# A change to a kernel

A Trainium2 kernel in Tile. Each change is traced through the code before it is run; then its result is given, and at the end why.

## The inputs

From the reference program:

~~~python
D_MODEL = 1024
BATCH = 1
SEQ = 256
DEPTH = 1
CHUNK = 64
HEAD_DIM = 64
FOX_HEADS = 8
HGRN_HEADS = 8
FOX_WIDTH = FOX_HEADS * HEAD_DIM
HGRN_WIDTH = HGRN_HEADS * HEAD_DIM
N_BRANCHES = 2
Q_BLOCK = 128
N_EXPERTS = 16
N_GROUPS = 4
EXPERTS_PER_GROUP = N_EXPERTS // N_GROUPS
TOP_K = 2
D_EXPERT = D_MODEL
MOE_BLOCK = 512
LN_EPS = 1e-5
RMS_EPS = 1e-6
MASK_VALUE = -1e30
ALPHA = (2 * DEPTH) ** 0.25
BETA = (8 * DEPTH) ** -0.25
IN_SIZES = (FOX_WIDTH, FOX_WIDTH, FOX_WIDTH, FOX_HEADS, HGRN_WIDTH, HGRN_WIDTH, HGRN_WIDTH, HGRN_WIDTH, N_BRANCHES * D_MODEL)
N_IN = sum(IN_SIZES)
VALUE_SLOTS = (2, 6)
FOX_F_SLOT = 3
kernel_name = 'hybrid_fox_hgrn2_grouped_moe_deepnorm'
_drawn_inputs = setup_inputs
def setup_inputs(seed: int = 0) -> dict:
    key = jax.random.key(seed)
    ks = jax.random.split(key, 24)
    nrm = jax.random.normal
    f32 = jnp.float32
    col_scale = jnp.concatenate([jnp.full((s,), BETA if i in VALUE_SLOTS else 1.0, f32) for i, s in enumerate(IN_SIZES)])
    fox_f_off = sum(IN_SIZES[:FOX_F_SLOT])
    b_in = 0.02 * nrm(ks[4], (DEPTH, N_IN), f32)
    b_in = b_in.at[:, fox_f_off:fox_f_off + FOX_HEADS].add(jnp.linspace(1.0, 4.0, FOX_HEADS))
    return {
        'x': nrm(ks[0], (BATCH, SEQ, D_MODEL), f32),
        'ln_in_g': 1.0 + 0.02 * nrm(ks[1], (D_MODEL,), f32),
        'ln_in_b': 0.02 * nrm(ks[2], (D_MODEL,), f32),
        'w_in': nrm(ks[3], (DEPTH, D_MODEL, N_IN), f32) * D_MODEL ** -0.5 * col_scale,
        'b_in': b_in,
        'w_fox_branch': nrm(ks[5], (DEPTH, FOX_WIDTH, D_MODEL), f32) * FOX_WIDTH ** -0.5 * BETA,
        'hgrn_lb_logits': 0.1 * nrm(ks[6], (DEPTH, HGRN_WIDTH), f32),
        'hgrn_norm_g': 1.0 + 0.02 * nrm(ks[7], (DEPTH, HGRN_WIDTH), f32),
        'w_hgrn_branch': nrm(ks[8], (DEPTH, HGRN_WIDTH, D_MODEL), f32) * HGRN_WIDTH ** -0.5 * BETA,
        'w_mix_out': nrm(ks[9], (DEPTH, D_MODEL, D_MODEL), f32) * D_MODEL ** -0.5 * BETA,
        'b_mix_out': 0.02 * nrm(ks[10], (DEPTH, D_MODEL), f32),
        'ln1_g': 1.0 + 0.02 * nrm(ks[11], (DEPTH, D_MODEL), f32),
        'ln1_b': 0.02 * nrm(ks[12], (DEPTH, D_MODEL), f32),
        'router_w': nrm(ks[13], (D_MODEL, N_EXPERTS), f32) * D_MODEL ** -0.5,
        'router_b': 0.01 * nrm(ks[14], (N_EXPERTS,), f32),
        'expert_w1': nrm(ks[15], (DEPTH, N_EXPERTS, D_MODEL, D_EXPERT), f32) * D_MODEL ** -0.5,
        'expert_w3': nrm(ks[16], (DEPTH, N_EXPERTS, D_MODEL, D_EXPERT), f32) * D_MODEL ** -0.5 * BETA,
        'expert_w2': nrm(ks[17], (DEPTH, N_EXPERTS, D_EXPERT, D_MODEL), f32) * D_EXPERT ** -0.5 * BETA,
        'ln2_g': 1.0 + 0.02 * nrm(ks[18], (DEPTH, D_MODEL), f32),
        'ln2_b': 0.02 * nrm(ks[19], (DEPTH, D_MODEL), f32),
    }
def setup_inputs(seed=0):
    import zlib
    import numpy as np
    out = dict(_drawn_inputs(seed))
    spreads = {}
    factors = {'hgrn_norm_g': 22.971,
     'ln2_g': 24.3,
     'ln2_b': 23.848,
     'b_mix_out': 2.724,
     'router_b': 2.692}
    for name, (base, spread) in spreads.items():
        noise = np.random.default_rng([zlib.crc32(name.encode()), seed]).standard_normal(out[name].shape)
        drawn = base * np.exp(spread * noise) if base else spread * noise
        out[name] = __import__('jax').numpy.asarray(drawn.astype(out[name].dtype))
    for name, factor in factors.items():
        out[name] = (out[name] * factor).astype(out[name].dtype)
    return out
~~~

## The kernel

This version passes the check below. Parts that the changes do not touch are left out, as marked.

~~~python
from contextlib import ExitStack
import numpy as np
import concourse.bass as bass
import concourse.tile as tile
from concourse import mybir
from concourse._compat import with_exitstack
F32 = mybir.dt.float32
F32R = mybir.dt.float32r
I32 = mybir.dt.int32
AF = mybir.ActivationFunctionType
OP = mybir.AluOpType
AX = mybir.AxisListType.X
ET = mybir.EngineType
PSUM = bass.MemoryType.PSUM
T, D, NE, S = 256, 1024, 16, 64
LN_EPS, RMS_EPS = 1e-5, 1e-6
ALPHA = 2.0 ** 0.25
NEG = 1e30
SAFE = 40.0
LAST = NE - 2
_C = {}
_n = 0
# ... lines 23 to 27 left out
NC_COLS, NC_FIRST = _n, _C["id"][1]
_R = {}
# ... lines 30 to 34 left out
NR_COLS = _n
@with_exitstack
def trunk(ctx: ExitStack, tc: tile.TileContext, x, cst_d, rows_d, wf, we, lvl_d, out):
    nc = tc.nc
    V, A, G, PE = nc.vector, nc.scalar, nc.gpsimd, nc.tensor
    def pool(name, bufs=1, **kw):
        return tc.alloc_tile_pool(name=name, bufs=bufs, **kw)
    def rows_bc(name, width=None):
        a, b = _R[name]
        b = a + width if width else b
        return bass.AP(tensor=rows_d.tensor, offset=rows_d.offset + a, ap=[[0, 128], [1, b - a]])
    const = ctx.enter_context(tc.tile_pool(name="const", bufs=1))
    X = ctx.enter_context(tc.tile_pool(name="x", bufs=1))
    HI = ctx.enter_context(tc.tile_pool(name="hi", bufs=4))
    ring = ctx.enter_context(tc.tile_pool(name="ring", bufs=3))
    EA = ctx.enter_context(tc.tile_pool(name="ea", bufs=1))
    E0 = ctx.enter_context(tc.tile_pool(name="e0", bufs=4))
    GP = tc.alloc_tile_pool(name="gp", bufs=1)
    P2 = tc.alloc_tile_pool(name="p2", bufs=1)
    P1 = ctx.enter_context(tc.tile_pool(name="p1", bufs=4, side="right"))
    PB = tc.alloc_tile_pool(name="pb", bufs=1, side="right")
    ps = ctx.enter_context(tc.tile_pool(name="ps", bufs=1, space=PSUM))
    ctx.enter_context(tc.manual_schedule(engines={ET.PE, ET.Activation, ET.DVE, ET.Pool}))
    def bank(tag, shape, name=None):
        return ps.tile(shape, F32, name=name or tag, tag=tag, bufs={"g": 4, "s": 2, "o": 2}[tag])
    xraw = X.tile([128, 2, D], F32, name="raw")
    cst = const.tile([128, NC_COLS], F32, name="cst")
    fr = {}
    def load_front(i, a=0, b=4096):
        if i not in fr:
            fr[i] = ring.tile([128, 4096], F32, name="w", tag="w")
        nc.sync.dma_start(fr[i][:, a:b], wf[i, :, a:b])
    for c in (slice(0, 512), slice(512, 1024)):
        nc.sync.dma_start(xraw[:, 0, c], x[0:128, c])
    nc.sync.dma_start(cst[:, 0:NC_FIRST], cst_d[:, 0:NC_FIRST])
# ... lines 70 to 75 left out
    rbc = PB.tile([128, 2072], F32, name="rbc")
    nc.sync.dma_start(rbc, rows_bc("bhi", 2072))
    inr = [GP.tile([128, D], F32, name=f"in_{n}", tag=t) for n, t in (("ing", "a"), ("inb", "b"), ("bmix", "c"))]
# ... lines 79 to 82 left out
    def C(name):
        a, b = _C[name]
        return cst[:, a:b]
    def RB(name):
        a, b = _R[name]
        return rbc[:, a:b]
# ... lines 89 to 91 left out
    eps_in = const.tile([128, 2], F32, name="eps")
    sm = const.tile([128, 96], F32, name="sm")
    hst = [P2.tile([128, 384], F32, name=f"hst{i}") for i in range(2)]
# ... lines 95 to 100 left out
    def warm(n, w):
        for _ in range(n):
            PE.matmul(wp[:, 0:w], hst[0][:, 0:128], hst[0][:, 0:w], start=True, stop=True)
    warm(11, 128)
    def mvs(tt):
        return sm[:, 48 + 2 * tt:50 + 2 * tt]
    def stats(tt, c, src, n=256):
        V.bn_stats(sm[:, 24 * tt + 6 * c:24 * tt + 6 * c + 6], src)
    def ln_scale(tt, n):
        mv = mvs(tt)
        V.bn_aggr(mv, sm[:, 24 * tt:24 * tt + 6 * n])
        A.activation(mv[:, 1:2], mv[:, 1:2], AF.Sqrt, bias=eps_in[:, 0:1])
        V.reciprocal(mv[:, 1:2], mv[:, 1:2])
        return mv
    KIND = ["tm", "fm", "fm", "tm", "fm", "fm", "tm", "fm", "fm", "fm", "fm", "f4", "f4", "tm", "tm"]
    split = {}
    NU = 8 * len(KIND)
    def on_pool(u):
        return u in (0, 1, 2) or 24 <= u < 56 and u % 2 == 1 or u >= 56 and u % 4 == 3
    def prep(u):
        if u >= NU:
            return
        c = u % 8
        src = fr[u // 8][c // 2][:, c % 2 * 512:c % 2 * 512 + 512] if u >= NU - 8 else fr[u // 8][:, c * 512:c * 512 + 512]
        hi = HI.tile([128, 512], F32R, name="hi", tag="hi")
        lo = HI.tile([128, 512], F32R, name="lo", tag="lo")
        if u in (28, 30):
            V.tensor_copy(hi, src)
        else:
            A.copy(hi, src)
        (G if on_pool(u) else V).tensor_sub(lo, src, hi.bitcast(F32))
        split[u] = hi, lo
    tmp = {}
    evac = {}
    done = []
    def mm(u, tts=(0, 1)):
        i, c = u // 8, u % 8
        hi, lo = split[u]
        rh, rl = operands[i]()
        if KIND[i] == "tm":
            for tt in tts:
                if c == 0:
                    tmp[tt] = ([(bank("g", [128, 256]), 0), (bank("o", [128, 256]), 256)] if i == 14 and tt == 1
                               else [(bank("g", [128, 512]), 0)])
                t = slice(tt * 128, (tt + 1) * 128)
                for p, a in tmp[tt]:
                    b = a + 512 // len(tmp[tt])
                    PE.matmul(p, rh(c)[:, t], hi[:, a:b], start=c == 0, stop=False, skip_group_check=True)
                    PE.matmul(p, rh(c)[:, t], lo[:, a:b], start=False, stop=False, skip_group_check=True)
                    PE.matmul(p, rl(c)[:, t], hi[:, a:b], start=False, stop=c == 7, skip_group_check=True)
                if c == 7:
                    done.append((i, tt, [p for p, _ in tmp[tt]]))
            return
        nk = 8 if KIND[i] == "fm" else 4
        k0 = 4 * (c % 2) if nk == 8 else 0
        if k0 == 0:
            tmp["p"] = bank("g", [128, T])
        p = tmp["p"]
        for kk in range(4):
            k, w = k0 + kk, slice(kk * 128, (kk + 1) * 128)
            PE.matmul(p, hi[:, w], rh(k), start=k == 0, stop=False)
            PE.matmul(p, hi[:, w], rl(k), start=False, stop=False)
            PE.matmul(p, lo[:, w], rh(k), start=False, stop=k == nk - 1)
        if k0 + 4 == nk:
            done.append((i, c // 2 if nk == 8 else c, p))
    def halves(name):
        t = [X.tile([128, 2, 2, T], F32R, name=name, tag="w", bufs=4) for _ in range(4)]
        return [lambda k, i=i: t[k // 2][:, i, k % 2, :] for i in range(2)], t
    xp, xt4 = halves("xp")
    def x_stats(tt):
        for h in range(2):
            stats(tt, h, xraw[:, tt, h * 512:(h + 1) * 512])
    def x_norm(tt, h):
        mv = mvs(tt)
        c = slice(h * 512, (h + 1) * 512)
        V.tensor_scalar(xraw[:, tt, c], xraw[:, tt, c], mv[:, 0:1], mv[:, 1:2], op0=OP.subtract, op1=OP.mult)
    xq = {}
    def x_turn(tt, j):
        p = bank("gggo"[j] if tt == 0 else "gsog"[j], [128, 2, 128])
        for i in range(2):
            k = 2 * j + i
            PE.transpose(p[:, i, :], xraw[:, tt, k * 128:(k + 1) * 128], ident)
        xq[tt, j] = p
    def x_affine(tt, j):
        p = xq[tt, j]
        if j == 0:
            xq["t", tt] = P2.tile([128, 8, 128], F32, name="xt", tag="hk" if tt else "lf")
        xt = xq["t", tt][:, 2 * j:2 * j + 2, :]
        for i in range(2):
            k = slice(2 * j + i, 2 * j + i + 1)
            if j % 2 == 0:
                V.tensor_scalar(xt[:, i, :], p[:, i, :], C("ing")[:, k], C("inb")[:, k], op0=OP.mult, op1=OP.add)
            else:
                A.activation(xt[:, i, :], p[:, i, :], AF.Identity, bias=C("inb")[:, k], scale=C("ing")[:, k])
        xq[tt, j] = xt
    def x_hi(tt, j):
        A.copy(xt4[j][:, 0, :, tt * 128:(tt + 1) * 128], xq[tt, j])
    def x_lo(tt, j):
        t = slice(tt * 128, (tt + 1) * 128)
        (G if j == 3 or (tt, j) == (1, 1) else V).tensor_sub(xt4[j][:, 1, :, t], xq[tt, j],
                                                             xt4[j][:, 0, :, t].bitcast(F32))
    operands = {i: (lambda: xp) for i in range(11)}
    def x_parts(tt, j):
        x_affine(tt, j)
        x_hi(tt, j)
        x_lo(tt, j)
# ... lines 207 to 215 left out
    warm(2, 128)
    prep(0)
    prep(1)
    x_affine(0, 0)
    x_affine(0, 1)
# ... lines 221 to 227 left out
    mm(1, (0,))
    prep(2)
    A.activation(mvs(1)[:, 1:2], mvs(1)[:, 1:2], AF.Sqrt, bias=eps_in[:, 0:1])
    V.reciprocal(mvs(1)[:, 1:2], mvs(1)[:, 1:2])
    x_norm(1, 0)
    prep(3)
    x_turn(1, 0)
    x_turn(1, 1)
    mm(2, (0,))
    mm(3, (0,))
    x_affine(1, 0)
    x_norm(1, 1)
    x_affine(1, 1)
    x_hi(1, 0)
    x_hi(1, 1)
    x_lo(1, 0)
    x_lo(1, 1)
    mm(0, (1,))
    x_turn(1, 2)
    x_turn(1, 3)
    mm(1, (1,))
    x_affine(0, 2)
    x_hi(0, 2)
    x_lo(0, 2)
    mm(2, (1,))
    prep(4)
    x_affine(1, 2)
    x_hi(1, 2)
    x_lo(1, 2)
    mm(3, (1,))
    prep(5)
    x_parts(0, 3)
    prep(6)
    x_parts(1, 3)
    prep(7)
    gA, bA, bM = inr
    resid = [lambda: (G.tensor_scalar(bA, bA, ALPHA, 0.0, op0=OP.mult, op1=OP.add),
                      G.tensor_scalar(gA, gA, ALPHA, 0.0, op0=OP.mult, op1=OP.add)),
             lambda: G.tensor_add(bA, bA, bM)]
    for tt in range(2):
        resid.append(lambda tt=tt: G.tensor_mul(xraw[:, tt, :], xraw[:, tt, :], gA))
        resid.append(lambda tt=tt: G.tensor_add(xraw[:, tt, :], xraw[:, tt, :], bA))
    lbt = const.tile([128, 20], F32, name="lbt")
    lb, omlb = lbt[:, 0:4], lbt[:, 4:8]
    nbhf = lbt[:, 8:12]
    e0, e1 = lbt[:, 12:16], lbt[:, 16:20]
    Ur = PB.tile([128, 256], F32R, name="ur")
    rst = P2.tile([128, T], F32, name="rst")
    def small():
        V.tensor_tensor(e0, C("lb"), C("lb"), op=OP.subtract)
        A.activation(e1, e0, AF.Sigmoid, scale=-1.0)
        A.activation(e0, e0, AF.Sigmoid)
        V.reciprocal(e1, e1)
        V.tensor_mul(e0, e0, e1)
        V.reciprocal(e1, e0)
        V.tensor_mul(e0, e0, e1)
        V.tensor_tensor(lb, e0, e0, op=OP.subtract)
        V.tensor_scalar(omlb, lb, -1.0, 1.0, op0=OP.mult, op1=OP.add)
        V.tensor_scalar(nbhf, C("bhf"), -1.0, None, op0=OP.mult)
    def small2():
        G.memset(rst, 1.0)
        for c in range(4):
            G.memset(rst[:, 64 * c:64 * c + 1], 0.0)
    def small4():
        late["wff"] = wff = P2.tile([128, 8, 32], F32, name="wff", tag="st", bufs=4)
        G.memset(wff, 0.0)
        G.tensor_copy(wff[:, :, 0:8], C("wff").rearrange("p (k c) -> p k c", c=8))
    def small3():
        V.tensor_copy(Ur, U)
    def p4(dt=F32, shape=(128, 4, T)):
        return P1.tile(list(shape), dt, name="p4", tag="p4")
    hv = GP.tile([128, 2, 512], F32, name="hv")
    lf = P2.tile([128, 4, T], F32, name="lf")
    hk = P2.tile([128, 4, T], F32, name="hk")
    hqt = P2.tile([128, 4, T], F32, name="hqt")
    qT = p4()
    kT = p4()
    vt = PB.tile([128, 2, 512], F32, name="vt")
    late = {}
    oH = {}
    oF = {}
    def ev_hv(tt, p):
        V.tensor_add(hv[:, tt, :], p[0], RB("bhi"))
    def ev_hf(b, p):
        A.activation(lf[:, b, :], p, AF.Sigmoid, bias=C("bhf")[:, b:b + 1])
        A.activation(hk[:, b, :], p, AF.Sigmoid, bias=nbhf[:, b:b + 1], scale=-1.0)
        V.tensor_scalar(lf[:, b, :], lf[:, b, :], omlb[:, b:b + 1], lb[:, b:b + 1], op0=OP.mult, op1=OP.add)
        V.tensor_scalar(hk[:, b, :], hk[:, b, :], omlb[:, b:b + 1], None, op0=OP.mult)
    def ev_hq(b, p):
        A.activation(hqt[:, b, :], p, AF.Sigmoid, bias=C("bhq")[:, b:b + 1])
        V.scalar_tensor_tensor(hqt[:, b, :], p, C("bhq")[:, b:b + 1], hqt[:, b, :], op0=OP.add, op1=OP.mult)
    def ev_hg(tt, p):
        if tt == 0:
            late["hgs"] = GP.tile([128, 2, 512], F32, name="hgs", tag="a")
        V.tensor_add(late["hgs"][:, tt, :], p[0], RB("bhg"))
    def hg_gate(tt):
        h = late["hgs"]
        s = P2.tile([128, 512], F32, name="sg", tag="st", bufs=4)
        A.activation(s, h[:, tt, :], AF.Sigmoid)
        G.tensor_mul(h[:, tt, :], h[:, tt, :], RB("ng"))
        G.tensor_mul(h[:, tt, :], h[:, tt, :], s)
    def ev_q(b, p):
        V.tensor_scalar(qT[:, b, :], p, C("bq")[:, b:b + 1], -0.125, op0=OP.add, op1=OP.mult)
    def ev_k(b, p):
        A.activation(kT[:, b, :], p, AF.Identity, bias=C("bk")[:, b:b + 1])
    def ev_v(tt, p):
        V.tensor_add(vt[:, tt, :], p[0], RB("bv"))
    def chunks(t):
        return t.rearrange("p (c s) -> p c s", s=64)
    rms = const.tile([128, 16], F32, name="rms")
    hrg = const.tile([128, 36], F32, name="hrg")
    hfl = const.tile([1, 1], I32, name="hfl")
    def hgrn_general(oh):
        lv = [P2.tile([128, 3, 128], F32, name="lv", tag="st", bufs=4) for _ in range(2)]
        for i in range(2):
            G.dma_start(lv[i], lvl_d[:, 3 * i:3 * i + 3, :])
        for j in range(4):
            B = P2.tile([128, T], F32, name="B", tag="b", bufs=2)
# ... lines 346 to 349 left out
            def scores(q, k, put):
                for hh in range(2):
                    r = slice(64 * hh, 64 * hh + 64)
                    p = bank("s", [128, 256])
                    for i in range(2):
                        c = slice(128 * i, 128 * i + 128)
                        PE.matmul(p[:, c], k[r, c], q[r, c], start=True, stop=True)
                    put(sts[hh], p)
            def masked(m):
                def put(st, p):
                    for i in range(2):
                        V.copy_predicated(st[:, 256 * i:256 * i + 128], m.bitcast(I32),
                                          p[:, 128 * i:128 * i + 128])
                return put
            scores(hqt[:, j, :], hk[:, j, :], masked(ident))
            for i in range(6):
                m = 1 << i
                q = P2.tile([128, T], F32, name="qp", bufs=2)
                k = P2.tile([128, T], F32, name="kp", bufs=2)
                dd = P2.tile([128, T], F32, name="Dd", bufs=2)
# ... lines 370 to 372 left out
                V.tensor_scalar(q, dd, 0.0, None, op0=OP.min)
                V.tensor_scalar(k, dd, 0.0, None, op0=OP.max)
                A.activation(q, q, AF.Exp)
                A.activation(k, k, AF.Exp, scale=-1.0)
# ... lines 377 to 379 left out
            q = P2.tile([128, T], F32, name="qp", bufs=2)
            k = P2.tile([128, T], F32, name="kp", bufs=2)
            dd = P2.tile([128, T], F32, name="Dd", bufs=2)
# ... lines 383 to 387 left out
            def put64(st, p):
                for i in range(2):
                    V.tensor_copy(st[0:64, 256 * i + 64:256 * i + 128], p[0:64, 128 * i + 64:128 * i + 128])
            scores(q, k, put64)
            q = P2.tile([128, T], F32, name="qp", bufs=2)
            k = P2.tile([128, T], F32, name="kp", bufs=2)
# ... lines 394 to 400 left out
            V.tensor_mul(k[:, 0:128], k[:, 0:128], hk[:, j, 0:128])
            for hh in range(2):
                r = slice(64 * hh, 64 * hh + 64)
                st = sts[hh]
                p = bank("s", [128, 128])
                PE.matmul(p, k[r, 0:128], q[r, 128:256], start=True, stop=True)
                V.tensor_copy(st[:, 128:256], p)
                h = 2 * j + hh
                hs = slice(64 * h, 64 * h + 64)
                PE.matmul(oh[0][:, hs], st[:, 0:128], hv[:, 0, hs], start=True, stop=True)
                PE.matmul(oh[1][:, hs], st[:, 128:256], hv[:, 0, hs], start=True, stop=False)
                PE.matmul(oh[1][:, hs], st[:, 256:384], hv[:, 1, hs], start=False, stop=True)
    d3 = lambda t: t.rearrange("p (b s) -> p b s", s=128)[:, 0:3:2, :]
    H = {}
    def h_ln(js):
        for j in js:
            A.activation(lf[:, j, :], lf[:, j, :], AF.Ln)
    def h_exps(j):
        B = P2.tile([128, T], F32, name="B", tag="b", bufs=2)
        Dd = P2.tile([128, T], F32, name="Dd", bufs=2)
        qp = P2.tile([128, T], F32, name="qp", bufs=2)
        kp = P2.tile([128, T], F32, name="kp", bufs=2)
        ex = P2.tile([128, 6], F32, name="ex", bufs=2)
# ... lines 424 to 427 left out
        V.tensor_tensor(chunks(Dd), Bc, r[:, :, None].to_broadcast([128, 4, 64]), op=OP.subtract)
        V.tensor_scalar(Dd, Dd, SAFE, -SAFE, op0=OP.min, op1=OP.max)
        A.activation(qp, Dd, AF.Exp)
        A.activation(kp, Dd, AF.Exp, scale=-1.0)
        V.tensor_add(ex[:, 0:2], r[:, 0:3:2], r[:, 1:4:2])
        V.scalar_tensor_tensor(ex[:, 2:6:3], r[:, 1:3], 2.0, r[:, 0:4:3], op0=OP.mult, op1=OP.add)
        V.tensor_copy(ex[:, 3:5], r[:, 1:3])
        A.activation(ex, ex, AF.Exp)
        H[j] = qp, kp, ex
    def h_mul(j):
        qp, kp, ex = H[j]
        qx = P2.tile([128, 4, 64], F32, name="qx", bufs=2)
        kx = P2.tile([128, 2, 64], F32, name="kx", bufs=2)
        V.tensor_mul(qp, qp, hqt[:, j, :])
        V.tensor_mul(kp, kp, hk[:, j, :])
        eb = lambda a: ex[:, a:a + 2][:, :, None].to_broadcast([128, 2, 64])
        V.tensor_tensor(qx[:, 0:2, :], chunks(qp)[:, 1:4:2, :], eb(0), op=OP.mult)
        V.tensor_tensor(qx[:, 2:4, :], chunks(qp)[:, 2:4, :], eb(4), op=OP.mult)
        V.tensor_tensor(kx, chunks(kp)[:, 0:2, :], eb(2), op=OP.mult)
        H[j] = qp, kp, qx, kx
    def h_scores(h):
        j, hh = h // 2, h % 2
        qp, kp, qx, kx = H[j]
        r = slice(64 * hh, 64 * hh + 64)
        p = bank("s", [128, 384])
        for i in range(2):
            PE.matmul(p[:, 256 * i:256 * i + 128], kp[r, 128 * i:128 * i + 128],
                      qp[r, 128 * i:128 * i + 128], start=True, stop=True)
            PE.matmul(p[0:64, 256 * i + 64:256 * i + 128], kp[r, 128 * i:128 * i + 64],
                      qx[r, i, :], start=True, stop=True)
        PE.matmul(p[:, 128:256], kx[r], qx[r, 2:4, :], start=True, stop=True)
        H["s", h] = p
    def h_mask(h):
        p, st = H.pop(("s", h)), hst[h % 2]
        V.copy_predicated(d3(st), tri.bitcast(I32)[:, None, :].to_broadcast([128, 2, 128]), d3(p))
        A.copy(st[:, 128:256], p[:, 128:256])
    def transposed(p, val, sts, j):
        hs = [slice(64 * (2 * j + hh), 64 * (2 * j + hh) + 64) for hh in range(2)]
        r = [slice(0, 64), slice(64, 128)]
        for hh in range(2):
            PE.matmul(p[r[hh], :], val[:, 0, hs[hh]], sts[hh][:, 0:256], start=True, stop=False,
                      skip_group_check=True)
        for hh in range(2):
            PE.matmul(p[r[hh], 128:256], val[:, 1, hs[hh]], sts[hh][:, 256:384], start=False, stop=True,
                      skip_group_check=True)
    def h_out(h):
        if h == 0:
            H["o"] = [bank("o", [128, 512]) for _ in range(2)]
        oh, st = H["o"], hst[h % 2]
        hs = slice(64 * h, 64 * h + 64)
        PE.matmul(oh[0][:, hs], st[:, 0:128], hv[:, 0, hs], start=True, stop=True)
        PE.matmul(oh[1][:, hs], st[:, 128:256], hv[:, 0, hs], start=True, stop=False)
        PE.matmul(oh[1][:, hs], st[:, 256:384], hv[:, 1, hs], start=False, stop=True)
    def h_range1():
        V.tensor_reduce(hrg[:, 32:33], hrg[:, 0:16], AX, OP.min)
    def h_range2():
        H["pr"] = bank("g", [1, 128])
        PE.transpose(H["pr"], hrg[:, 32:33], ident)
    def h_range3():
        V.tensor_reduce(hrg[0:1, 33:34], H["pr"], AX, OP.min)
        V.tensor_scalar(hfl, hrg[0:1, 33:34], -SAFE, None, op0=OP.is_lt)
    def h_check():
        big = nc.values_load(hfl, engines=(ET.PE, ET.Activation, ET.DVE, ET.Pool), min_val=0, max_val=1)
        with tc.If(big > 0):
            hgrn_general(H["o"])
    def h_square(tt):
        H["q", tt] = sq = P2.tile([128, 512], F32, name="sq", tag="st", bufs=4)
        A.activation(sq, H["o"][tt], AF.Square)
    def h_sum(tt):
        V.tensor_reduce(rms[:, 8 * tt:8 * tt + 8], H["q", tt].rearrange("p (h d) -> p h d", d=64), AX, OP.add)
    def h_rms():
        A.activation(rms, rms, AF.Sqrt, bias=eps_in[:, 1:2], scale=1.0 / 64)
        V.reciprocal(rms, rms)
    def h_norm(tt):
        H["ot", tt] = ot = P2.tile([128, 512], F32, name="ot", tag="st", bufs=4)
        V.tensor_tensor(ot.rearrange("p (h d) -> p h d", d=64), H["o"][tt].rearrange("p (h d) -> p h d", d=64),
                        rms[:, 8 * tt:8 * tt + 8][:, :, None].to_broadcast([128, 8, 64]), op=OP.mult)
        G.tensor_mul(ot, ot, late["hgs"][:, tt, :])
    def feat_pe(ot):
        p = bank("g", [128, 4, 128])
        for j in range(4):
            PE.transpose(p[:, j, :], ot[:, j * 128:(j + 1) * 128], ident)
        return p
    def feat_split(p, o, tt):
        t = slice(tt * 128, (tt + 1) * 128)
        A.copy(o["h"][:, :, t], p)
        V.tensor_sub(o["l"][:, :, t], p, o["h"][:, :, t].bitcast(F32))
    F = {}
    f = const.tile([128, 3, 16], F32, name="ff")
    lfr = const.tile([128, 2, 16], F32R, name="lfr")
    fs = const.tile([128, 56], F32, name="fs")
    mn, sums, rs = fs[:, 0:16], fs[:, 16:32], fs[:, 32:56].rearrange("p (h b) -> p h b", b=3)
    def f_proj():
        pf, wff = bank("g", [128, T]), late["wff"]
        for tt in range(2):
            for k in range(8):
                r = slice(32 * (k % 4), 32 * (k % 4) + 32)
                PE.matmul(pf[r, tt * 128:(tt + 1) * 128], wff[:, k, :], xq["t", tt][:, k, :],
                          start=k < 4, stop=k >= 4, skip_group_check=True)
        F["pf"] = pf
    def f_copy():
        F["ffs"] = P2.tile([128, T], F32, name="ffs", tag="st", bufs=4)
        A.copy(F["ffs"], F["pf"])
    def f_turn():
        F["p"] = bank("g", [128, 2, 128])
        for tt in range(2):
            PE.transpose(F["p"][:, tt, :], F["ffs"][:, tt * 128:(tt + 1) * 128], ident)
    def f_log():
        f0 = f[:, 0, :].rearrange("p (a b) -> p a b", b=8)
        V.tensor_reduce(f0, F["p"].rearrange("p a (g c) -> p a c g", c=32)[:, :, 0:8, :], AX, OP.add)
        V.tensor_tensor(f0, f0, RB("bff")[:, None, :].to_broadcast([128, 2, 8]), op=OP.add)
        V.tensor_scalar(f[:, 1, :], f[:, 0, :], -1.0, None, op0=OP.mult)
        V.tensor_tensor(f[:, 1, :], f[:, 0, :], f[:, 1, :], op=OP.max)
        A.activation(f[:, 1, :], f[:, 1, :], AF.Sigmoid)
    def f_log2():
        A.activation(f[:, 1, :], f[:, 1, :], AF.Ln)
        V.tensor_scalar(f[:, 2, :], f[:, 0, :], 0.0, None, op0=OP.min)
        V.tensor_add(f[:, 2, :], f[:, 2, :], f[:, 1, :])
        V.tensor_copy(lfr[:, 0, :], f[:, 2, :])
        V.tensor_sub(lfr[:, 1, :], f[:, 2, :], lfr[:, 0, :].bitcast(F32))
    def f_sum(j):
        pF = bank("g", [128, 2, 2, 128])
        for hh in range(2):
            h = 2 * j + hh
            for part in range(2):
                PE.matmul(pF[:, hh], lfr[:, part, h:h + 1].to_broadcast([128, 128]), Ur,
                          start=part == 0, stop=False)
            for part in range(2):
                PE.matmul(pF[:, hh, 1], lfr[:, part, 8 + h:9 + h].to_broadcast([128, 128]),
                          Ur[:, 0:128], start=False, stop=part == 1)
        F["F", j] = pF
    def f_mask(j):
        pF = F.pop(("F", j))
        nf = late["P3"].tile([128, 2, 3, 128], F32, name="nf", bufs=2)
        mk = C("mk")[:, None, :].to_broadcast([128, 2, 128])
        V.tensor_tensor(nf[:, :, 0, :], pF[:, :, 0, :], mk, op=OP.add)
        V.tensor_tensor(nf[:, :, 2, :], pF[:, :, 1, :], mk, op=OP.add)
        A.copy(nf[:, :, 1, :], pF[:, :, 0, :])
        F["n", j] = nf
    def f_scores(h):
        j, hh = h // 2, h % 2
        r = slice(64 * hh, 64 * hh + 64)
        p = bank("s", [128, 384])
        PE.matmul(p[:, 0:128], qT[r, j, 0:128], kT[r, j, 0:128], start=True, stop=True)
        PE.matmul(p[:, 128:384], qT[r, j, 128:256], kT[r, j, :], start=True, stop=True)
        F["s", h] = p
    def f_soft(h):
        p = F.pop(("s", h))
        nfh = F["n", h // 2][:, h % 2].rearrange("p b s -> p (b s)")
        L = late["P3"].tile([128, 384], F32, name="L", bufs=3)
        for tt, c in ((0, slice(0, 128)), (1, slice(128, 384))):
            i = slice(8 * tt + h, 8 * tt + h + 1)
            V.tensor_tensor_reduce(L[:, c], p[:, c], nfh[:, c], 1.0, 3e38, OP.add, OP.min, mn[:, i])
            A.activation(L[:, c], L[:, c], AF.Exp, bias=mn[:, i], scale=-1.0, accum_out=sums[:, i])
        F["L", h] = L
    def f_scale(h):
        V.reciprocal(rs[:, h, 0:1], sums[:, h:h + 1])
        V.reciprocal(rs[:, h, 1:3], sums[:, 8 + h:9 + h].to_broadcast([128, 2]))
        L3 = F["L", h].rearrange("p (b s) -> p b s", s=128)
        G.tensor_tensor(L3, L3, rs[:, h, :, None].to_broadcast([128, 3, 128]), op=OP.mult)
    def f_flip(h):
        L = F.pop(("L", h))
        pt = bank("s", [128, 384])
        for i in range(3):
            PE.transpose(pt[:, i * 128:(i + 1) * 128], L[:, i * 128:(i + 1) * 128], ident)
        F["t", h] = pt
    def f_probs(h):
        pts = late["P3"].tile([128, 384], F32, name="pts", bufs=2)
        A.copy(pts, F.pop(("t", h)))
        F["P", h] = pts
    def f_out(j):
        if j == 0:
            F["o"] = [bank("o", [128, 2, T]) for _ in range(2)]
        transposed(F["o"][j // 2][:, j % 2, :], vt, [F.pop(("P", 2 * j + hh)) for hh in range(2)], j)
    def f_split(i):
        if i == 0:
            oF["h"], oF["l"] = p4(F32R), p4(F32R)
        js = slice(2 * i, 2 * i + 2)
        A.copy(oF["h"][:, js, :], F["o"][i])
        V.tensor_sub(oF["l"][:, js, :], F["o"][i], oF["h"][:, js, :].bitcast(F32))
    def ev_gate(n):
        def ev(b, p):
            i = 4 * n + b
            A.activation(late["gates"][:, i, :], p, AF.Sigmoid if i >= NID else AF.Identity, bias=C("bg")[:, i:i + 1])
        return ev
    NID = 9
    def gate_bulk(a, b):
        g = late["gates"][:, a:b, :]
        A.activation(g, g, AF.Sigmoid)
    def ev_hgrn(b, p):
        g = late["gates"][:, 8 + b, :]
        V.tensor_mul(g, p, g)
    def ev_fox(b, p):
        g = late["gates"]
        V.tensor_mul(g[:, b, :], p, g[:, b, :])
        G.tensor_add(g[:, b, :], g[:, b, :], g[:, 8 + b, :])
    def mix_split(b):
        g, t = late["gates"][:, b:b + 2, :], late["mt"][b // 2]
        mh, ml = t[:, 0], t[:, 1]
        A.copy(mh, g)
        V.tensor_sub(ml, g, mh.bitcast(F32))
    rT = {}
    def mix_add(half, tt, ps):
        for i, p in enumerate(ps):
            w = 512 // len(ps)
            c = slice(half * 512 + i * w, half * 512 + (i + 1) * w)
            V.tensor_add(xraw[:, tt, c], xraw[:, tt, c], p)
    def mix_stats(half, tt, js=(0, 1)):
        for i in js:
            stats(tt, 2 * half + i, xraw[:, tt, half * 512 + i * 256:half * 512 + (i + 1) * 256])
    def mix_turn(half, tt, n=1):
        q = bank("s", [128, 4, 128])
        rT[half, tt] = HI.tile([128, 4, 128], F32, name="rT", tag="lo" if tt > half else "hi")
        for a in range(n):
            for i in range(4 // n * a, 4 // n * (a + 1)):
                k = 4 * half + i
                PE.transpose(q[:, i, :], xraw[:, tt, k * 128:(k + 1) * 128], ident)
        return q
    def mix_copy(half, tt, q, n=1):
        for a in range(n):
            c = slice(4 // n * a, 4 // n * (a + 1))
            A.copy(rT[half, tt][:, c, :], q[:, c, :])
    wg = const.tile([128, 8, 16], F32, name="wg")
    cb = const.tile([128, 16], F32, name="cb")
    cm = const.tile([128, 16], F32, name="cm")
    W = {}
    def w_scale():
        wr3 = C("wr").rearrange("p (k e) -> p k e", e=16)
        W["t"] = t = late["P3"].tile([128, 8, 16], F32, name="wt")
        W["s"] = s = late["P3"].tile([128, 2, 16], F32, name="ws")
        V.tensor_tensor(wg, wr3, C("g1")[:, :, None].to_broadcast([128, 8, 16]), op=OP.mult)
        V.tensor_tensor(t, wr3, C("b1")[:, :, None].to_broadcast([128, 8, 16]), op=OP.mult)
        for i, v in enumerate((wg, t)):
            V.tensor_reduce(s[:, i, :], v.rearrange("p k e -> p e k"), AX, OP.add)
    def w_sums():
        W["p"] = bank("g", [128, 32])
        PE.matmul(W["p"], ones_c, W["s"].rearrange("p i e -> p (i e)"), start=True, stop=True)
    def w_centre():
        p = W["p"].rearrange("p (i e) -> p i e", e=16)
        V.tensor_add(cb, p[:, 1, :], C("br"))
        V.tensor_scalar(cm, p[:, 0, :], 1.0 / D, None, op0=OP.mult)
        V.tensor_tensor(wg, wg, cm[:, None, :].to_broadcast([128, 8, 16]), op=OP.subtract)
# ... lines 670 to 685 left out
    def load_exp(pl, n=1):
        for _ in range(n):
# ... lines 688 to 703 left out
            else:
                t = pl.tile([128, 4096], F32, name="w", tag="w")
# ... lines 706 to 713 left out
    SPLIT = 11
    def slot(pl):
        if pl in parts4:
            return [part(pl) for _ in range(4)]
        t = pl.tile([128, 4096], F32, name="w", tag="w")
        return [t[:, i * 1024:(i + 1) * 1024] for i in range(4)]
    def part(pl):
        return pl.tile([128, 1024], F32, name="w", tag="p4" if pl is P1 else "w", bufs=4)
    def step():
        nxt[0] += 1
        if nxt[0] == SPLIT:
            nxt[0] += 1
    def load_parts(e, m, pl, n):
        ts = exl.setdefault((e, m), [])
        for _ in range(n):
            t = part(pl)
            nc.sync.dma_start(t, we[e, m, :, len(ts) * 1024:(len(ts) + 1) * 1024])
            ts.append(t)
    def claim(pl):
        em = order[nxt[0]]
        home[em] = pl
        step()
        return em
    def wcol(e, m, k, nh):
        t = exl[e, m][k]
        return t[nh] if isinstance(t, list) else t[:, nh * 512:nh * 512 + 512]
    def load_early():
        home[0, 1] = E0
        load_parts(0, 1, E0, 4)
        load_exp(EA)
    pe, mid, post = {}, {}, {}
    def at(d, i, fn, *a):
        d.setdefault(i, []).append(lambda: fn(*a))
# ... lines 747 to 749 left out
    at(post, 3, small4)
    at(pe, 5, f_proj)
    at(post, 5, f_copy)
    at(pe, 6, f_turn)
    at(post, 6, f_log)
    for n, r in enumerate(resid):
        at(post, 4 + n, r)
    at(post, 12, h_ln, (0, 1, 2, 3))
    at(post, 12, f_log2)
    for h in range(8):
        at(pe, 17 + h, h_out, h)
        at(pe, max(16, 15 + h), h_scores, h)
        at(post, max(16, 15 + h), h_mask, h)
    for j in range(4):
        at(post, 13 + 2 * j, h_exps, j)
        at(post, 14 + 2 * j, h_mul, j)
    at(post, 20, h_range1)
    at(pe, 21, h_range2)
    at(post, 21, h_range3)
    at(post, 20, hg_gate, 0)
    at(post, 21, hg_gate, 1)
    at(post, 24, h_check)
# ... lines 772 to 778 left out
    def h_feat_pe(tt):
        if tt == 0:
            oH["h"], oH["l"] = p4(F32R), p4(F32R)
        H["f", tt] = feat_pe(H["ot", tt])
    def h_feat(tt):
        feat_split(H["f", tt], oH, tt)
    for tt in range(2):
        at(pe if tt else mid, 28 + tt, h_feat_pe, tt)
        at(post, 29, h_feat, tt)
    at(post, 16, load_early)
    def phase3():
        P2.release()
        GP.release()
        late["GA"] = ctx.enter_context(tc.tile_pool(name="ga", bufs=1))
        late["E1"] = ctx.enter_context(tc.tile_pool(name="e1", bufs=4))
        late["P3"] = tc.alloc_tile_pool(name="p3", bufs=1)
        late["gates"] = late["GA"].tile([128, 16, T], F32, name="gates", tag="w")
        parts4.append(late["E1"])
        exl[0, 0] = [None, None]
        load_parts(0, 0, late["E1"], 2)
        home[order[SPLIT]] = late["E1"]
        load_parts(*order[SPLIT], late["E1"], 2)
    at(pe, 29, phase3)
    for j in range(4):
        at(pe, 29 + 2 * j, f_sum, j)
        at(post, 29 + 2 * j, f_mask, j)
    for j in range(4):
        at(pe, 34 + 2 * j, f_out, j)
    for h in range(8):
        at(pe, 32 + h, f_flip, h)
        at(post, 32 + h, f_probs, h)
        at(post, 31 + h, f_scale, h)
    for h in range(8):
        at(pe, 30 + h, f_scores, h)
        at(post, 30 + h, f_soft, h)
    at(post, 38, gate_bulk, 0, 5)
    at(post, 39, gate_bulk, 5, NID)
    at(post, 38, f_split, 0)
    at(post, 40, f_split, 1)
    def phase4():
        late["P3"].release()
        PB.release()
        late["E2"] = ctx.enter_context(tc.tile_pool(name="e2", bufs=1))
        late["E3"] = ctx.enter_context(tc.tile_pool(name="e3", bufs=4))
        load_exp(late["E2"])
        fr[14] = [late["E3"].tile([128, 1024], F32, name="w", tag="w") for _ in range(4)]
        for c in range(4):
            nc.sync.dma_start(fr[14][c], wf[14, :, c * 1024:(c + 1) * 1024])
    at(post, 36, w_scale)
    at(pe, 38, w_sums)
    at(post, 38, w_centre)
    at(post, 40, phase4)
    def mixed():
        late["mp"], late["mt"] = halves("mp")
    at(pe, 45, mixed)
    for n in range(4):
        at(post, 50 + n, mix_split, 2 * n)
    def phase5():
        parts4.append(P1)
        late["P1"] = claim(P1)
        load_parts(*late["P1"], P1, 2)
    def phase6():
        load_parts(*late["P1"], P1, 2)
    def phase7():
        load_exp(late["GA"])
# ... lines 844 to 848 left out
    def turn0(tt):
        W["q"][tt] = mix_turn(0, tt)
    def copy0(tt):
        mix_copy(0, tt, W["q"][tt])
    for tt in range(2):
        at(pe, 57, turn0, tt)
        at(post, 57, copy0, tt)
    def logits(half, tts=(0, 1)):
        for tt in tts:
            if half == 0:
                W["l", tt] = bank("g", [128, 16])
            for i in range(4):
                k = 4 * half + i
                PE.matmul(W["l", tt], rT[half, tt][:, i, :], wg[:, k, :], start=k == 0, stop=k == 7,
                          skip_group_check=True)
    def last_parts():
        if not late.get("last"):
            parts4.extend((late["E3"], X))
            late["last"] = [(claim(pl), pl) for pl in (late["E3"], X)]
        for em, pl in late["last"]:
            load_parts(*em, pl, 1)
    for i in range(2, 60):
        for fn in pe.get(i, ()):
            fn()
        ready, done[:] = list(done), []
        if i > 2:
            prep(2 * i + 3)
        if i == 59:
            break
# ... lines 878 to 880 left out
        for fn in post.get(i, ()):
            fn()
        prep(2 * i + 4)
        for fn in mid.get(i, ()):
            fn()
# ... lines 886 to 895 left out
    pos = const.tile([128, 2, 16], F32, name="pos")
    gw = const.tile([128, 2, 16], F32, name="gw")
    sel = const.tile([128, 2, 16], F32, name="sel")
    lg = const.tile([128, 2, 16], F32, name="lg")
    t16 = const.tile([128, 5, 2, 16], F32, name="t16")
    t4 = const.tile([128, 2, 4], F32, name="t4")
    z = const.tile([128, 8, 2], F32, name="z")
    nmr = const.tile([128, 2], F32, name="nmr")
    cfl = const.tile([1, 1], I32, name="cfl")
    ga = const.tile([128, 16], F32, name="ga")
    V.tensor_scalar(ga[:, 0:8], C("g1"), ALPHA, None, op0=OP.mult)
    V.tensor_scalar(ga[:, 8:16], C("b1"), ALPHA, None, op0=OP.mult)
    def norm1(tt):
        A.activation(raw[:, tt, :], raw[:, tt, :], AF.Identity, bias=nmr[:, tt:tt + 1], scale=mvs(tt)[:, 1:2])
    def logit(tt):
        V.scalar_tensor_tensor(lg[:, tt, :], W["l", tt], mvs(tt)[:, 1:2], cb, op0=OP.mult, op1=OP.add)
    def warm1(n):
        p = bank("g", [128, 128])
        for _ in range(n):
            PE.matmul(p, ident, ident, start=True, stop=True)
# ... lines 916 to 919 left out
    loT = [HI.tile([128, 512], F32, name=f"f{i}", tag="lo") for i in range(4)]
# ... lines 921 to 948 left out
    def b2(t, n):
        return t[:, :, None].to_broadcast([128, 2, n])
    def red(dst, src, op=OP.max):
        V.tensor_reduce(dst, src, AX, op)
    hiT = [HI.tile([128, 512], F32, name=f"e{i}", tag="hi") for i in range(4)]
    xg = [t.rearrange("p (k s) -> p k s", s=128) for t in hiT[0:2]]
    oneh = hiT[2][:, 0:256].rearrange("p (t a s) -> p t a s", t=2, a=2)
    oneh2 = hiT[2][:, 0:256].rearrange("p (t s) -> p t s", t=2)
    GT = hiT[2][:, 256:512].rearrange("p (t s) -> p t s", t=2)
    sg, hT, y = hiT[3], loT[0:2], loT[2:4]
    acc = [[bank("s" if tt else "o", [128, 512], f"acc{tt}{nh}") for nh in range(2)] for tt in range(2)]
    def residual(tt):
        for nh in range(2):
            t = y[nh].rearrange("p (k s) -> p k s", s=128)
            p = bank("g", [128, 4, 128])
            for i in range(4):
                k = 4 * nh + i
                PE.transpose(p[:, i, :], raw[:, tt, k * 128:(k + 1) * 128], ident)
            for i in range(4):
                k = 4 * nh + i
                A.activation(t[:, i, :], p[:, i, :], AF.Identity, bias=ga[:, 8 + k:9 + k], scale=ga[:, k:k + 1])
    def residual_add(tt):
        for nh in range(2):
            t = y[nh].rearrange("p (k s) -> p k s", s=128)
            for i in range(4):
                PE.matmul(acc[tt][nh][:, i * 128:(i + 1) * 128], t[:, i, :], ident, start=False, stop=False,
                          skip_group_check=True)
    d16 = C("desc")
    pm, w, s1, s2, n1 = [t16[:, i] for i in range(5)]
    def first(src, s, i):
        red(z[:, i], src)
        for tt in range(2):
            V.scalar_tensor_tensor(w[:, tt, :], src[:, tt, :], z[:, i, tt:tt + 1], d16, op0=OP.is_ge, op1=OP.mult)
        red(z[:, i + 1], w)
        if s is s1:
            V.tensor_tensor(n1, w, b2(z[:, i + 1], 16), op=OP.not_equal)
        V.tensor_tensor(s, w, b2(z[:, i + 1], 16), op=OP.is_equal)
# ... lines 986 to 999 left out
    def gates():
# ... lines 1001 to 1014 left out
        PE.matmul(pc, ones_c, sel[:, 1, :], start=False, stop=True)
        V.tensor_reduce(sm[0:1, 60:61], pc[0:1, :], AX, OP.max)
        V.tensor_scalar(cfl, sm[0:1, 60:61], float(S), None, op0=OP.is_gt)
    def find(e):
        V.tensor_tensor(oneh, iota[:, None, None, 0:S].to_broadcast([128, 2, 2, S]),
                        pos[:, :, e:e + 2][:, :, :, None].to_broadcast([128, 2, 2, S]), op=OP.is_equal)
    def gather(g):
        p = bank("g", [128, 4, 128])
        for i in range(4):
            k = 4 * g + i
            for tt in range(2):
                PE.matmul(p[:, i, :], raw[:, tt, k * 128:(k + 1) * 128], oneh2[:, tt, :], start=tt == 0, stop=tt == 1)
        return p
    def gather_put(g, p):
        t = xg[g]
        if g == 0:
            bc = lambda n: C(n)[:, 0:4, None].to_broadcast([128, 4, 128])
            V.tensor_tensor(t, p, bc("g1"), op=OP.mult)
            V.tensor_tensor(t, t, bc("b1"), op=OP.add)
        else:
            for i in range(4):
                A.activation(t[:, i, :], p[:, i, :], AF.Identity, bias=C("b1")[:, 4 + i:5 + i],
                             scale=C("g1")[:, 4 + i:5 + i])
    def gate_lists(e):
        V.tensor_tensor(oneh, oneh, gw[:, :, e:e + 2][:, :, :, None].to_broadcast([128, 2, 2, S]), op=OP.mult)
    def turn_lists():
        p = bank("g", [128, 2, 128])
        for tt in range(2):
            PE.transpose(p[:, tt, :], oneh2[:, tt, :], ident)
        A.copy(GT, p)
    def up(e, m, halves=(0, 1), h=None):
        h = h or bank("g", [128, 512])
        for kh in halves:
            for k in range(4):
                for nh in range(2):
                    PE.matmul(h[64 * nh:64 * nh + 64, :], xg[kh][:, k, 64 * (e % 2):64 * (e % 2) + 64],
                              wcol(e, m + kh, k, nh), start=kh + k == 0, stop=kh == 1 and k == 3)
            load_exp(home[e, m + kh])
        return h
    def turn_pe():
        p = bank("g", [128, 4, 128])
        for i in range(4):
            PE.transpose(p[:, i, :], sg[:, i * 128:(i + 1) * 128], ident)
        return p
    def down(e, half, py):
        for f in range(4 * half, 4 * half + 4):
            c0 = (f % 4) * 128 + (f // 4) * 64
            for nh in range(2):
                for a in range(2):
                    wt = exl[e + a, 4 + f // 4][f % 4]
                    PE.matmul(py[nh][64 * a:64 * a + 64, :], hT[a][:, c0:c0 + 64], wt[:, nh * 512:nh * 512 + 512],
                              start=f == 0, stop=f == 7)
        for a in range(2):
            load_exp(home[e + a, 4 + half])
    def combine(start):
        for tt in range(2):
            for nh in range(2):
                PE.matmul(acc[tt][nh], GT[:, tt, :], y[nh], start=start, stop=False, skip_group_check=True)
    def down2(c, fs):
        q = 256 if c else 512
        if fs[0] == 0:
            W["y"] = bank("g", [128, q])
        for f in fs:
            c0 = (f % 4) * 128 + (f // 4) * 64
            for a in range(2):
                w = exl[LAST + a, 5][2 * c - 2 + f // 4][:, f % 4 * 256:] if c else exl[LAST + a, 4][f // 2][:, f % 2 * 512:]
                PE.matmul(W["y"][64 * a:64 * a + 64, :], hT[a][:, c0:c0 + 64], w[:, 0:q], start=f == 0, stop=f == 7)
        if fs[-1] == 7:
            A.copy(y[1][:, c * 256 - 256:c * 256] if c else y[0], W["y"])
    def combine2(c):
        cs = slice(c * 256 - 256, c * 256) if c else slice(0, 512)
        for tt in range(2):
            PE.matmul(acc[tt][c > 0][:, cs], GT[:, tt, :], y[c > 0][:, cs], start=False, stop=True,
                      skip_group_check=True)
    par = {}
    def norm_params():
        pl = next(p for p in free if p not in parts4)
        a = pl.tile([128, 4096], F32, name="par", tag="w")
# ... lines 1093 to 1107 left out
    def more_slots():
        t1, t3 = [t.rearrange("p (k s) -> p k s", s=128) for t in tm[0:2]]
        t2 = tm[2][:, 0:512].rearrange("p (k s) -> p k s", s=128)
        sgm, hh, yb = tm[2][:, 512:1024], tm[3][:, 0:512], tm[3][:, 512:1024]
        sh = sm[:, 64:66]
        for e in range(NE):
# ... lines 1114 to 1116 left out
            for b in range(2):
# ... lines 1118 to 1136 left out
                for fh in range(2):
# ... lines 1138 to 1143 left out
                    A.activation(sgm, h[0], AF.Sigmoid)
                    V.tensor_mul(hh, h[0], sgm)
                    V.tensor_mul(hh, hh, h[2])
                    pt = bank("g", [128, 4, 128])
                    for i in range(4):
                        PE.transpose(pt[:, i, :], hh[:, i * 128:(i + 1) * 128], ident)
                    V.tensor_copy(t3[:, 4 * fh:4 * fh + 4, :], pt)
                for nh in range(2):
# ... lines 1152 to 1177 left out
    def up0(h, k):
        for nh in range(2):
            PE.matmul(h[64 * nh:64 * nh + 64, :], xg[k // 4][:, k % 4, 0:64], wcol(0, k // 4, k % 4, nh),
                      start=k == 2, stop=k == 1)
        if k == 3:
            load_parts(*order[SPLIT], late["E1"], 2)
        if k == 7:
            load_exp(home[0, 1])
# ... lines 1186 to 1279 left out
    src = [a[1][:, 256:512] for a in acc]
# ... lines 1281 to 1291 left out
def _cols(v):
    return np.ascontiguousarray(v.reshape(-1, 128).T)
def _fm(w):
    k, b = w.shape[0] // 128, w.shape[1] // 128
    return w.reshape(k, 128, b, 128).transpose(1, 2, 0, 3).reshape(128, -1)
def _tm(w):
    return w.reshape(-1, 128, w.shape[1]).transpose(1, 0, 2).reshape(128, -1)
# ... lines 1299 to 1302 left out
    fq, fk, fv, ff, hq, hf, hi, hg, gt = [slice(o[n], o[n + 1]) for n in range(9)]
# ... lines 1304 to 1340 left out
def kernel(**inputs):
# ... lines 1342 to 1345 left out
    for name, a in layout(inputs).items():
        arrays[f"in_{name}_dram"] = a
        args.append(nc.dram_tensor(f"in_{name}_dram", a.shape, mybir.dt.from_np(a.dtype), kind="ExternalInput").ap())
    args.append(nc.dram_tensor("out_0_dram", (T, D), F32, kind="ExternalOutput").ap())
# ... lines 1350 to 1354 left out
~~~

## The check

Each version is built for the chip and then run in the instruction-level simulator with its race detector on. The run must end, and the outputs must be finite and agree with the reference within bounds. A version can fail by a data race, a semaphore race, a deadlock, NaN or inf, wrong values, a read of memory that it has not written, or a refusal by the build. The simulator fills memory that was never written with NaN and refuses most reads of bytes that still belong to an earlier tile. Tile gives a tile its slot at its first write; tiles of one tag take their slots in the order in which the code first writes them, while other ready work may be reordered; a deadlock over slots is found when the kernel is built.

## Change 1, to the kernel above

~~~diff
--- before.py
+++ after.py
@@ -114,6 +114,7 @@
         return mv
     KIND = ["tm", "fm", "fm", "tm", "fm", "fm", "tm", "fm", "fm", "fm", "fm", "f4", "f4", "tm", "tm"]
     split = {}
+    HP = [4,7]
     NU = 8 * len(KIND)
     def on_pool(u):
         return u in (0, 1, 2) or 24 <= u < 56 and u % 2 == 1 or u >= 56 and u % 4 == 3
@@ -126,6 +127,8 @@
         lo = HI.tile([128, 512], F32R, name="lo", tag="lo")
         if u in (28, 30):
             V.tensor_copy(hi, src)
+        elif u in HP:
+            G.tensor_copy(hi, src)
         else:
             A.copy(hi, src)
         (G if on_pool(u) else V).tensor_sub(lo, src, hi.bitcast(F32))
@@ -234,6 +237,7 @@
     x_turn(1, 0)
     x_turn(1, 1)
     mm(2, (0,))
+    prep(4)
     mm(3, (0,))
     x_affine(1, 0)
     x_norm(1, 1)
@@ -250,12 +254,11 @@
     x_hi(0, 2)
     x_lo(0, 2)
     mm(2, (1,))
-    prep(4)
+    prep(5)
     x_affine(1, 2)
     x_hi(1, 2)
     x_lo(1, 2)
     mm(3, (1,))
-    prep(5)
     x_parts(0, 3)
     prep(6)
     x_parts(1, 3)
@@ -445,18 +448,20 @@
         V.tensor_tensor(qx[:, 2:4, :], chunks(qp)[:, 2:4, :], eb(4), op=OP.mult)
         V.tensor_tensor(kx, chunks(kp)[:, 0:2, :], eb(2), op=OP.mult)
         H[j] = qp, kp, qx, kx
-    def h_scores(h):
-        j, hh = h // 2, h % 2
+    rows2 = [slice(0, 64), slice(64, 128)]
+    def h_scores(j):
         qp, kp, qx, kx = H[j]
-        r = slice(64 * hh, 64 * hh + 64)
-        p = bank("s", [128, 384])
+        ps2 = [bank("s", [128, 384]) for _ in range(2)]
         for i in range(2):
-            PE.matmul(p[:, 256 * i:256 * i + 128], kp[r, 128 * i:128 * i + 128],
-                      qp[r, 128 * i:128 * i + 128], start=True, stop=True)
-            PE.matmul(p[0:64, 256 * i + 64:256 * i + 128], kp[r, 128 * i:128 * i + 64],
-                      qx[r, i, :], start=True, stop=True)
-        PE.matmul(p[:, 128:256], kx[r], qx[r, 2:4, :], start=True, stop=True)
-        H["s", h] = p
+            c = slice(128 * i, 128 * i + 128)
+            for p, r in zip(ps2, rows2):
+                PE.matmul(p[:, 256 * i:256 * i + 128], kp[r, c], qp[r, c], start=True, stop=True)
+            for p, r in zip(ps2, rows2):
+                PE.matmul(p[0:64, 256 * i + 64:256 * i + 128], kp[r, 128 * i:128 * i + 64], qx[r, i, :],
+                          start=True, stop=True)
+        for p, r in zip(ps2, rows2):
+            PE.matmul(p[:, 128:256], kx[r], qx[r, 2:4, :], start=True, stop=True)
+        H["s", 2 * j], H["s", 2 * j + 1] = ps2
     def h_mask(h):
         p, st = H.pop(("s", h)), hst[h % 2]
         V.copy_predicated(d3(st), tri.bitcast(I32)[:, None, :].to_broadcast([128, 2, 128]), d3(p))
@@ -564,17 +569,17 @@
         V.tensor_tensor(nf[:, :, 2, :], pF[:, :, 1, :], mk, op=OP.add)
         A.copy(nf[:, :, 1, :], pF[:, :, 0, :])
         F["n", j] = nf
-    def f_scores(h):
-        j, hh = h // 2, h % 2
-        r = slice(64 * hh, 64 * hh + 64)
-        p = bank("s", [128, 384])
-        PE.matmul(p[:, 0:128], qT[r, j, 0:128], kT[r, j, 0:128], start=True, stop=True)
-        PE.matmul(p[:, 128:384], qT[r, j, 128:256], kT[r, j, :], start=True, stop=True)
-        F["s", h] = p
+    def f_scores(j):
+        ps2 = [bank("s", [128, 384]) for _ in range(2)]
+        for p, r in zip(ps2, rows2):
+            PE.matmul(p[:, 0:128], qT[r, j, 0:128], kT[r, j, 0:128], start=True, stop=True)
+        for p, r in zip(ps2, rows2):
+            PE.matmul(p[:, 128:384], qT[r, j, 128:256], kT[r, j, :], start=True, stop=True)
+        F["s", 2 * j], F["s", 2 * j + 1] = ps2
     def f_soft(h):
         p = F.pop(("s", h))
         nfh = F["n", h // 2][:, h % 2].rearrange("p b s -> p (b s)")
-        L = late["P3"].tile([128, 384], F32, name="L", bufs=3)
+        L = late["P3"].tile([128, 384], F32, name="L", bufs=4)
         for tt, c in ((0, slice(0, 128)), (1, slice(128, 384))):
             i = slice(8 * tt + h, 8 * tt + h + 1)
             V.tensor_tensor_reduce(L[:, c], p[:, c], nfh[:, c], 1.0, 3e38, OP.add, OP.min, mn[:, i])
@@ -756,10 +761,11 @@
         at(post, 4 + n, r)
     at(post, 12, h_ln, (0, 1, 2, 3))
     at(post, 12, f_log2)
-    for h in range(8):
-        at(pe, 17 + h, h_out, h)
-        at(pe, max(16, 15 + h), h_scores, h)
-        at(post, max(16, 15 + h), h_mask, h)
+    for j in range(4):
+        at(pe, 16 + 2 * j, h_scores, j)
+        for h in (2 * j, 2 * j + 1):
+            at(post, 16 + 2 * j, h_mask, h)
+            at(pe, 17 + 2 * j, h_out, h)
     for j in range(4):
         at(post, 13 + 2 * j, h_exps, j)
         at(post, 14 + 2 * j, h_mul, j)
@@ -804,13 +810,13 @@
         at(post, 29 + 2 * j, f_mask, j)
     for j in range(4):
         at(pe, 34 + 2 * j, f_out, j)
-    for h in range(8):
-        at(pe, 32 + h, f_flip, h)
-        at(post, 32 + h, f_probs, h)
-        at(post, 31 + h, f_scale, h)
-    for h in range(8):
-        at(pe, 30 + h, f_scores, h)
-        at(post, 30 + h, f_soft, h)
+    for j in range(4):
+        at(pe, 30 + 2 * j, f_scores, j)
+        for h in (2 * j, 2 * j + 1):
+            at(post, 30 + 2 * j, f_soft, h)
+            at(post, 31 + 2 * j, f_scale, h)
+            at(pe, 33 + 2 * j, f_flip, h)
+            at(post, 33 + 2 * j, f_probs, h)
     at(post, 38, gate_bulk, 0, 5)
     at(post, 39, gate_bulk, 5, NID)
     at(post, 38, f_split, 0)
~~~

### Trace

1. The diff, hunk by hunk.
   - `HP = [4,7]`: a new Python list.
   - `prep`: for `u` 4 and 7, `hi` (pool `HI`, tag "hi", F32R, [128, 512]) is written by `G.tensor_copy` instead of `A.copy`.
   - `prep(4)` moves up to between `mm(2, (0,))` and `mm(3, (0,))`.
   - `prep(5)` takes the old place of `prep(4)`, and the later `prep(5)` line goes.
   - `h_scores` takes `j` and fills two "s" banks, one per row half.
   - `f_scores` does the same; `L` in `P3` goes from 3 to 4 buffers.
   - The H schedule: scores at pe 16+2j, masks at post 16+2j, outs at pe 17+2j.
   - The F schedule: scores at pe 30+2j, soft at post 30+2j, scale at post 31+2j, flip at pe 33+2j, probs at post 33+2j.

2. Operands of the Pool copy. For `u=4`, `src` is `fr[0][:, 2048:2560]` in SBUF, F32, and `hi` is in SBUF. The Trainium skill's GPSIMD reference lists `tensor_copy` among the engine's operations, and no PSUM is involved. `on_pool(4)` is false (4 is not in 0, 1, 2 and is below 24), so `lo` comes from `V.tensor_sub`, reading `hi` after the Pool write. The same holds for 7. `HP` is defined before `prep` first runs. The operands are legal.

3. Slots of `HI` around the moved `prep(4)`. `HI` has `bufs=4`, so tag "hi" has 4 slots and tag "lo" has 4.
   - `prep(0)`, `prep(1)`, `prep(2)`, `prep(3)` come first in the printed order. They fill hi slots 0 to 3 and lo slots 0 to 3.
   - `prep(4)` asks for a fifth tile of each tag, so it needs the tiles of unit 0 back.

4. Who still reads unit 0? `mm` does `hi, lo = split[u]`, and for "tm" (`KIND[0]`) it reads `hi` and `lo` per `tt`. The front splits the two token halves: `mm(0, (1,))` is printed after `x_lo(1, 1)`, and it reads `hi[:, a:b]` and `lo[:, a:b]` of unit 0. In the old order `prep(4)` stood after `mm(2, (1,))`, by which time `mm(0, (1,))` had been issued. In the new order `prep(4)` precedes it. A tile is released only after all its accessors, so the first writes of unit 4's tiles wait for `mm(0, (1,))`.

5. Does `mm(0, (1,))` need anything queued behind that wait? Its stationary operand is `rh(0)[:, 128:256]`, that is `xt4[0][:, 0, 0, 128:256]`, and `rl(0)` is the matching low part.
   - `x_hi(1, 0)` (ACT) writes the first, from `xq[1, 0]`.
   - `x_affine(1, 0)` writes `xq[1, 0]`; with `j == 0` this is `V.tensor_scalar`, on DVE.
   - `x_lo(1, 0)` has j=0 and (tt, j) not (1, 1), so it is `V.tensor_sub`, on DVE.
   - Both are written after `prep(4)`.

6. The DVE queue under the new order is: `x_norm(1, 0)`, `lo` of unit 3, `lo` of unit 4, `x_affine(1, 0)`, `x_norm(1, 1)`, `x_lo(1, 0)`. `lo` of unit 4 needs two things: `hi` of unit 4, which Pool writes, and lo slot 0. Pool's copy needs hi slot 0. Both slots are freed by `mm(0, (1,))`.

   The chain is therefore: `mm(0, (1,))` waits on `x_affine(1, 0)`, which stands behind `lo` of unit 4 on DVE, which waits on `mm(0, (1,))`. That is a cycle.

7. Could the scheduler lift `x_affine(1, 0)` over the blocked subtraction? The kernel enters `tc.manual_schedule(engines={ET.PE, ET.Activation, ET.DVE, ET.Pool})`, naming DVE and Pool, so their order is the written one. The Trainium skill's PSUM page also gives ScalarE, VectorE and GpSimdE queues as strict FIFO, so nothing overtakes at run time. PE offers no escape either: `mm(3, (0,))` does not free unit 0, and only `mm(0, (1,))` ends its use. Lines 221 to 227 are left out, but whatever they issue cannot remove the printed later read of unit 0. The cycle stands.

8. `prep(5)` in its new place follows `mm(2, (1,))`, with `mm(0, (1,))` and `mm(1, (1,))` already written. It needs unit 1's tiles, whose last reader is `mm(1, (1,))`. This move alone is sound.

9. H schedule. For j=0, scores run at pe 16 from `h_mul(0)` at post 14. They take both "s" banks, and the masks read them at post 16. For j=1, exps are at post 15, mul at post 16 and scores at pe 18. For j=3, mul is at post 20, scores at pe 22 and outs at pe 23, before `h_check` at post 24. With `qp` at 2 buffers, j=2 writes at post 17, after the pe 16 reads of j=0. `hst` is rewritten at post 18, after the outs at pe 17. Row-half pairs write separate banks, which meets the PSUM page's warning about different row tiles in one bank.

10. F schedule. "s" use alternates: scores at 30, 32; flip at 33; scores at 34; flip at 35; and so on, each pair read in the same iteration's post. `L` of j=2 is written at post 34 into slots flipped at pe 33, so four buffers suffice. `pts` of j=1 is written at post 35, after `f_out(0)` at pe 34. The last probs are at post 39, before `f_out(3)` at pe 40 and `phase4` at post 40.

11. Space for the fourth `L`: 1536 bytes. `GA` 16384, `E1` 16384 and `P3` (nf 6144, L 6144, pts 3072, wt 512, ws 128) give 48768. The released `GP` (16384) and `P2` (about 35900 from printed tiles) gave about 52300 in the same place, so it fits.

12. Weighing. The attention regrouping, the bank use and the larger `L` hold. The one fault is the earlier `prep(4)`: a fifth tile in a four-slot ring whose oldest tile is still to be read by `mm(0, (1,))`, which itself depends on DVE work written behind the blocked subtraction. It does not depend on timing. The forecast is a slot deadlock, found when the kernel is built.

Verdict before the run: it deadlocks (chance of passing: 5 in 100).

### Result

The version deadlocked.

~~~text
DeadlockException: Deadlock detected!
Tile hi_208 (needed by I-210, InstTensorCopy from kernel.py::131) is waiting for a slot of tag 'hi' (without tag= or offset=, a tile's tag is its name) of pool 'hi' (bufs=4); all of that tag's slots are held by hi_161, hi_165, hi_188, hi_195.
Tile w_340 (needed by I-341, InstDMACopy from kernel.py::66) is waiting for a slot of tag 'w' (without tag= or offset=, a tile's tag is its name) of pool 'ring' (bufs=3); all of that tag's slots are held by w_102, w_112, w_95.
Tile w_3586 (needed by I-3587, InstDMACopy from kernel.py::735) is waiting for a slot of tag 'w' (without tag= or offset=, a tile's tag is its name) of pool 'e0' (bufs=4); all of that tag's slots are held by w_849, w_851, w_853, w_855.
Tile w_3603 (needed by I-3604, InstDMACopy from kernel.py::716) is waiting for a slot of tag 'w' (without tag= or offset=, a tile's tag is its name) of pool 'ea' (bufs=1); all of that tag's slots are held by w_857.
If the tiles on a line above must be live at the same time, raise bufs= for their tag or give some of them another tag.
  line 1356, in kernel: with tile.TileContext(nc) as tc:
~~~

## Trying a fix

Steps 4 to 6 found this fault. `hi_208` is unit 4's tile; `hi_161`, `hi_165`, `hi_188` and `hi_195` hold units 0 to 3. The repair must put `prep(4)` behind `mm(0, (1,))`; directly behind it is the earliest printed place that breaks the cycle.

~~~diff
--- before.py
+++ after.py
@@ -238,5 +238,4 @@
     x_turn(1, 1)
     mm(2, (0,))
-    prep(4)
     mm(3, (0,))
     x_affine(1, 0)
@@ -248,4 +247,5 @@
     x_lo(1, 1)
     mm(0, (1,))
+    prep(4)
     x_turn(1, 2)
     x_turn(1, 3)
~~~

Unit 0's last reader now precedes unit 4's first writes, and its inputs `x_affine(1, 0)`, `x_hi(1, 0)` and `x_lo(1, 0)` precede them too. `prep(5)` still follows `mm(1, (1,))`. The `ring`, `e0` and `ea` lines should go with the blocked queues. The new place is earlier than the passing kernel's, so a PSUM bank wait involving left-out lines is a small risk. Chance of passing: 88 in 100.

The patched version passed the check.

The run confirms that `prep(4)` directly behind `mm(0, (1,))` cures the deadlock and that the whole patched version passes in the simulator; it was not run on a chip. The Pool copies, the earlier `prep(5)`, the regrouped scores and the fourth `L` passed together, none tested alone. The patch gives up the place before `mm(3, (0,))`. The try said that the repair must put `prep(4)` behind `mm(0, (1,))` and that this is the earliest printed place that breaks the cycle; that is too strict. By the code, directly behind `x_lo(1, 1)` would break it too (not run): the two writes of unit 4 would wait for `mm(0, (1,))`, but everything that it needs would stand ahead of them. By the code, a place after `mm(2, (1,))`, ahead of `prep(5)`, would also do (not run).

## Why change 1 failed

The rule is that a tile's slot is free only after the last use of its earlier tile, while a manual schedule keeps each listed engine's written order. It comes from the code and from the build's allocation of slots. Before the change, `prep(4)` stood after `mm(2, (1,))`, so unit 0's last reader and everything that it needs were already written.

The build stops while the instructions are being ordered, so no program exists and nothing reaches a chip.

The trace in hindsight. The forecast was right, by the real cause. Steps 3 to 7 decided it, and they hold.

Recounted: 1536 bytes for one `L`; `P3` as listed totals 16000, which with 32768 for `GA` and `E1` gives 48768.

Step 7 touched on lines left out, yet the printed later read of unit 0 suffices. Step 11's `P2` size came from printed tiles only.

The failing run settles the early `prep(4)`; it did not run the regrouped scores or the fourth `L`. The patched version keeps both and passed, so they hold in that version.

To carry over. When a tile request moves earlier under a manual schedule, count the tag's live tiles at the new place, find the last use of each, and check whether, for every one of them, that use, or anything that it needs directly or through other instructions, stands behind the moved work in an engine's order.
